# A change to a kernel

A Trainium2 kernel in raw Bass. Each change is traced through the code before it is run; then its result is given, and at the end why.

## The inputs

From the reference program:

~~~python
D_MODEL = 1024
BATCH = 1
SEQ = 1024
DEPTH = 1
DEC_BATCH = 1
DEC_SEQ = 64
PAST_LEN = 256
CHUNK = 64
Q_BLOCK = 128
MIX_WIDTH = D_MODEL
N_DIFF_HEADS = 4
DIFF_HEAD_DIM = 64
DIFF_WIDTH = N_DIFF_HEADS * 2 * DIFF_HEAD_DIM
N_DSA_HEADS = 8
N_DSA_KV_HEADS = 2
DSA_HEAD_DIM = 64
DSA_WIDTH = N_DSA_HEADS * DSA_HEAD_DIM
N_IDX_HEADS = 4
IDX_HEAD_DIM = 64
DSA_TOPK = 256
N_ATTN_HEADS = N_DIFF_HEADS + N_DSA_HEADS
NUM_BUCKETS = 32
MAX_DISTANCE = 256
D_FF = -(-8 * D_MODEL // (3 * 256)) * 256
IN_SIZES = (DIFF_WIDTH, DIFF_WIDTH, DIFF_WIDTH,
            DSA_WIDTH, N_DSA_KV_HEADS * DSA_HEAD_DIM, N_DSA_KV_HEADS * DSA_HEAD_DIM,
            N_IDX_HEADS * IDX_HEAD_DIM, IDX_HEAD_DIM, N_IDX_HEADS)
IN_WIDTH = sum(IN_SIZES)
RMS_EPS = 1e-6
NEG_INF = -1e30
kernel_name = "hymba_diffattn_dsa_streaming_step"
_drawn_inputs = setup_inputs
def setup_inputs(seed: int = 0) -> dict:
    key = jax.random.key(seed)
    ks = jax.random.split(key, 32)
    nrm = lambda k, s: jax.random.normal(k, s, dtype=jnp.float32)
    D = D_MODEL
    return {
        "x_prompt": nrm(ks[0], (BATCH, SEQ, D)),
        "x_sample": nrm(ks[1], (DEC_BATCH, DEC_SEQ, D)),
        "cache_diff_k": nrm(ks[2], (DEPTH, DEC_BATCH, PAST_LEN, N_DIFF_HEADS, 2 * DIFF_HEAD_DIM)),
        "cache_diff_v": nrm(ks[3], (DEPTH, DEC_BATCH, PAST_LEN, N_DIFF_HEADS, 2 * DIFF_HEAD_DIM)),
        "cache_dsa_k": nrm(ks[4], (DEPTH, DEC_BATCH, PAST_LEN, N_DSA_KV_HEADS, DSA_HEAD_DIM)),
        "cache_dsa_v": nrm(ks[5], (DEPTH, DEC_BATCH, PAST_LEN, N_DSA_KV_HEADS, DSA_HEAD_DIM)),
        "cache_dsa_kidx": nrm(ks[6], (DEPTH, DEC_BATCH, PAST_LEN, IDX_HEAD_DIM)),
        "c_prompt": nrm(ks[7], (BATCH, D)),
        "c_sample": nrm(ks[8], (DEC_BATCH, D)),
        "w_ada": nrm(ks[9], (DEPTH, D, 6 * D)) * (0.5 * D ** -0.5),
        "b_ada": nrm(ks[10], (DEPTH, 6 * D)) * 0.01,
        "g_pre_mix": 1.0 + 0.05 * nrm(ks[11], (DEPTH, D)),
        "g_post_mix": 1.0 + 0.05 * nrm(ks[12], (DEPTH, D)),
        "g_pre_ffn": 1.0 + 0.05 * nrm(ks[13], (DEPTH, D)),
        "g_post_ffn": 1.0 + 0.05 * nrm(ks[14], (DEPTH, D)),
        "w_in": nrm(ks[15], (DEPTH, D, IN_WIDTH)) * D ** -0.5,
        "lambda_q1": 0.1 * nrm(ks[16], (DEPTH, DIFF_HEAD_DIM)),
        "lambda_k1": 0.1 * nrm(ks[17], (DEPTH, DIFF_HEAD_DIM)),
        "lambda_q2": 0.1 * nrm(ks[18], (DEPTH, DIFF_HEAD_DIM)),
        "lambda_k2": 0.1 * nrm(ks[19], (DEPTH, DIFF_HEAD_DIM)),
        "g_subln": 1.0 + 0.05 * nrm(ks[20], (DEPTH, 2 * DIFF_HEAD_DIM)),
        "w_out": nrm(ks[21], (DEPTH, MIX_WIDTH, D)) * MIX_WIDTH ** -0.5,
        "w_gate_up": nrm(ks[22], (DEPTH, D, 2 * D_FF)) * D ** -0.5,
        "w_down": nrm(ks[23], (DEPTH, D_FF, D)) * D_FF ** -0.5,
        "rel_bias_table": 0.5 * nrm(ks[24], (NUM_BUCKETS, N_ATTN_HEADS)),
    }
def setup_inputs(seed=0):
    import zlib
    import numpy as np
    out = dict(_drawn_inputs(seed))
    spreads = {}
    factors = {'b_ada': 3.025,
     'g_post_mix': 3.801,
     'g_pre_ffn': 2.864,
     'g_post_ffn': 3.899,
     'g_subln': 4.458}
    for name, (base, spread) in spreads.items():
        noise = np.random.default_rng([zlib.crc32(name.encode()), seed]).standard_normal(out[name].shape)
        drawn = base * np.exp(spread * noise) if base else spread * noise
        out[name] = __import__('jax').numpy.asarray(drawn.astype(out[name].dtype))
    for name, factor in factors.items():
        out[name] = (out[name] * factor).astype(out[name].dtype)
    return out
~~~

## The kernel

This version passes the check below. Parts that the changes do not touch are left out, as marked.

~~~python
from contextlib import ExitStack
import math
import concourse.bass as bass
import numpy as np
from concourse import mybir
ALU = mybir.AluOpType
ACT = mybir.ActivationFunctionType
F32 = mybir.dt.float32
F32R = mybir.dt.float32r
BF16 = mybir.dt.bfloat16
ARENA = 207872
D = 1024
KB = D // 128
SEQ, DEC, PAST = 1024, 64, 256
TOK = SEQ + DEC
KEYS = SEQ + PAST + DEC
NT = 9
# ... lines 18 to 24 left out
BUCKETS, MAXD = 32, 256
NREL = 1152
CHUNKS = [(0, 352), (352, 352), (704, 384)]
BLOCKS = [("iq", 0, 2304, 128), ("ik", 0, 2560, 68), ("iq", 1, 2432, 128),
# ... lines 29 to 33 left out
NB = len(BLOCKS)
# ... lines 35 to 37 left out
ADA_W = 256
N_ADA = 6 * D // ADA_W
ADA_FIRST = 2 * D // ADA_W
def rows_of(t):
    return 128 if t < 8 else DEC
# ... lines 43 to 62 left out
LATE_POINTS = 3 * 13
def dots_tiles(b):
# ... lines 65 to 78 stand in the diff
NSTEPS = 8 * NT
SLOTS = NSTEPS + 3
# ... lines 81 to 93 left out
def late_parts(slot, point):
    at = 3 * slot + point
# ... lines 96 to 116 left out
def bias_row_onehot():
    rel = 127 - np.arange(NREL)
    nb = BUCKETS // 2
# ... lines 120 to 126 left out
def build(nc, I, O):
    ctx = ExitStack()
    with ctx:
        def sb(name, shape, dt=F32):
            return ctx.enter_context(nc.sbuf_tensor(name, shape, dt))
        def ps(name, cols, dt=F32):
            return ctx.enter_context(nc.psum_tensor(name, [128, cols], dt))
        def sem(name):
            return ctx.enter_context(nc.semaphore(name))
        ident = sb("ident", [128, 128])
        identb = sb("identb", [128, 128], BF16)
        cols = sb("cols", [128, 97])
        pick = sb("pick", [128, 2])
        modT = sb("modT", [128, 48, 2])
        scaleA = sb("scaleA", [128, 2, KB, 2])
# ... lines 142 to 145 left out
        lam = sb("lam", [128, 8])
        iwn = sb("iwn", [128, NT, NH_I])
        stat = sb("stat", [128, 64])
# ... lines 149 to 161 left out
        base = [0]
        arena = ctx.enter_context(nc.sbuf_tensor("arena", [128, ARENA // 4], F32))
        A0 = arena_offset(nc, arena)
        def place(name, shape, dt, off):
            size = int(np.prod(shape[1:])) * (2 if dt == BF16 else 4)
            assert off + size <= ARENA, (name, off + size)
            t = nc.alloc_sbuf_tensor_at(name, shape, dt, offset=A0 + off)
            base[0] = off + size
            return t
        def then(name, shape, dt=F32):
            return place(name, shape, dt, (base[0] + 31) // 32 * 32)
        kTp = place("kTp", [128, NH_D, SEQ], F32, 0)
        skDp = then("skDp", [128, 2, SEQ])
        vsbp_off = base[0]
        work = place("work", [128, WORK_N], F32, 45312)
        kTd = place("kTd", [128, NH_D, KEYS - SEQ], F32, ARENA - 7680)
        skDd = then("skDd", [128, 2, KEYS - SEQ])
# ... lines 179 to 202 stand in the diff
        rrow = then("rrow", [12, NREL])
        tab = then("tab", [BUCKETS, 12])
        scrap = place("scrap", [128, WORK_N], mybir.dt.uint8, 168448)
        vsbp = place("vsbp", [128, 8, 640], F32, vsbp_off)
        eq = place("eq", [128, 1024], BF16, 63488)
        scrap2 = place("scrap2", [128, 1024], mybir.dt.uint8, 63488)
# ... lines 209 to 229 left out
        base[0] = 116736
# ... lines 231 to 254 left out
        S = [ps(f"S{m}", 1024) for m in range(2)]
        T = [ps(f"T{m}", 512) for m in range(2)]
        PJW = ps("PJ", 1024)
        PJ = [PJW[:, 0:512], PJW[:, 512:1024]]
# ... lines 259 to 261 left out
        r_dram = nc.dram_tensor("r_scratch", [12, NREL], F32, kind="Internal").ap()
# ... lines 263 to 325 left out
        x2_stored = [sem(f"x2_stored{i}") for i in range(2)]
        ld_params = sem("ld_params")
# ... lines 328 to 335 stand in the diff
        t_filled = [sem(f"t_filled{i}") for i in range(2)]
        t_freed = [sem(f"t_freed{i}") for i in range(2)]
# ... lines 338 to 344 stand in the diff
        x_squared = sem("x_squared")
# ... lines 346 to 353 stand in the diff
        chunk_out = sem("chunk_out")
        nat_stored = [sem(f"nat_stored{i}") for i in range(2)]
        q_stored = [sem(f"q_stored{i}") for i in range(2)]
        r_made = sem("r_made")
        r_out = sem("r_out")
        r_stored = sem("r_stored")
        dots_done = sem("dots_done")
        relu_done = sem("relu_done")
# ... lines 362 to 370 stand in the diff
                    eng.wait_ge(lows[i], (count + 1 - i) // 2)
        def t_wait_free(eng, key):
            g = T_INDEX[key]
            if g >= 2:
                eng.wait_ge(t_freed[g % 2], g // 2)
            return T[g % 2]
        def t_wait_full(eng, key):
            g = T_INDEX[key]
            eng.wait_ge(t_filled[g % 2], g // 2 + 1)
            return T[g % 2]
        def t_wait_freed(eng, key):
            g = T_INDEX[key]
            eng.wait_ge(t_freed[g % 2], g // 2 + 1)
        def filled(key):
            return t_filled[T_INDEX[key] % 2]
        def freed(key):
            return t_freed[T_INDEX[key] % 2]
        def low_rows(eng, highs, lows, low, rows, high, t):
            r, c = rows_of(t), 128 * t
# ... lines 390 to 395 stand in the diff
            return [(0, c0, SEQ - c0), (SEQ - c0, SEQ + PAST, c0 + n - SEQ)]
        def keys_at(prompt, decode, part, h, k, n):
            return prompt[part, h, k:k + n] if k < SEQ else decode[part, h, k - SEQ:k - SEQ + n]
        def nat_source(b, t):
            kind, h, _, w = BLOCKS[b]
# ... lines 401 to 439 left out
        block = ctx.enter_context(nc.Block())
        @block.sync
        def _(sp):
# ... lines 443 to 458 stand in the diff
                _, _, c, n = BLOCKS[b]
                sp.dma_start(wraw[:, b % 2, :, 0:n], I["w_in"].rearrange("(k p) n -> p k n", p=128)
# ... lines 461 to 481 stand in the diff
                sp.dma_start(cachek[:, i, 512:640], I["c_sk"][r].rearrange("p h e -> p (h e)")
                             ).then_inc(ld_cache, 16)
                sp.dma_start(cachek[:, i, 640:704], I["c_ik"][r]).then_inc(ld_cache, 16)
            def store_nat(b):
                prompt, sample, w = nat_outputs(b)
                for q in range(3):
                    t_wait_freed(sp, ("nat", b, q))
# ... lines 489 to 491 left out
            sp.wait_ge(r_out, 3)
            sp.dma_start(r_dram, rrow[:, :]).then_inc(r_stored, 16)
# ... lines 494 to 497 left out
            for b in range(NB):
# ... lines 499 to 507 left out
                if b in QBLOCKS:
                    sp.wait_ge(chunk_out, 3 * (b + 1))
# ... lines 510 to 519 left out
            def load_e(e):
# ... lines 521 to 524 left out
                for p0, c0, c1 in bias_pieces(t):
                    src = bass.AP(tensor=r_dram.tensor, offset=j * NREL + (0 if t < 8 else 64) + p0 + c0,
                                  ap=[[1, 64], [1, c1 - c0]])
                    sp.dma_start(ering[p0:p0 + 64, e % 4, c0:c1], src).then_inc(ld_e[e % 4], 16)
            def load_tile(t):
# ... lines 530 to 534 left out
                if t < 8:
                    v = vsbp[:, t, :]
                    rows = slice(128 * t, 128 * t + 128)
# ... lines 538 to 548 left out
            for i in range(2):
                rows = slice(128 * i, 128 * i + 128)
# ... lines 551 to 572 left out
            def load_rows(t):
# ... lines 574 to 576 left out
                src = I["x_p"][128 * t:128 * (t + 1), :] if t < 8 else I["x_s"]
# ... lines 578 to 614 left out
            for part, rows in enumerate((slice(0, 128), slice(64, 128))):
                n = rows.stop - rows.start
                sp.dma_start(gate2[rows, part, :], g_dram[16 + 8 * part:24 + 8 * part, :]
                             .rearrange("(a k) c -> a (k c)", a=1).broadcast_to([n, D])).then_inc(ld_gate2, 16)
            sp.wait_ge(y_stored, 16 * NT)
        @block.gpsimd
        def _(pool):
# ... lines 622 to 628 left out
            pool.tensor_scalar(identn[:, :], identb[:, :], -NEG, None, ALU.mult).then_inc(consts, 1)
            pool.memset(csil[:, :, :], 0.0).then_inc(csil_zero, 1)
            for i in range(3):
                if i:
                    pool.wait_ge(pick_made, i)
                pool.tensor_tensor(pick[:, :], ident[:, 0:2] if i == 0 else pick[:, :],
                                   ident[:, 32 * i + 32:32 * i + 34], ALU.add).then_inc(pick_made, 1)
# ... lines 636 to 638 left out
            def rsqrt_mean(at, n, done, p0=0):
                r = at.shape[0]
                pool.tensor_scalar(at, at, 1.0 / n, EPS, ALU.mult, ALU.add).then_inc(pchain, 1)
                pchain_n[0] += 1
                pool.wait_ge(pchain, pchain_n[0])
                pool.tensor_tensor(at, at, minus_half[p0:p0 + r, :], ALU.pow).then_inc(done, 1)
            def low_w(b):
                pool.wait_ge(w_hi, b + 1)
# ... lines 647 to 663 stand in the diff
                pool.memset(target[:, 1, i:i + 1], float(2 * k - n - 1)).then_inc(targets_set, 1)
                pool.memset(target[:, 2, i:i + 1], float(n - k + 1)).then_inc(targets_set, 1)
            pool.memset(count[:, :], 0.0).then_inc(targets_set, 1)
            for b in range(2, NB):
                low_w(b)
            pool.wait_ge(chunk_done, 3 * NB)
# ... lines 670 to 734 left out
            def add_to_output(t):
                pool.wait_ge(y_scaled, t + 1)
                pool.dma_start(y_out(t), yacc[y_rows(t), t, :], accum_op=ALU.add).then_inc(y_stored, 16)
            for i in range(2):
                pool.wait_ge(x2_stored[i], 16 * ((NT + 1 - i) // 2))
            for t in range(NT):
                rows = y_rows(t)
                at = mss[rows, 0, t:t + 1]
                pool.wait_ge(y_mean, t + 1)
                pool.tensor_tensor(at, at, minus_half[rows, :], ALU.pow).then_inc(y_rms, 1)
# ... lines 745 to 748 left out
        @block.scalar
        def _(act):
            t_wait_freed(act, ("params",))
            act.wait_ge(csil_zero, 1)
            nc.scalar.activation(csil[:, :, 0:2], cols[:, 0:16].rearrange("p (g k) -> p k g", g=2), ACT.Silu
                                 ).then_inc(silu_done, 1)
# ... lines 755 to 773 stand in the diff
                for j in range(4):
                    k = 4 + j
                    last = nc.scalar.activation(dst[:, t % 2, k, 0:r], bank[:, 128 * j:128 * j + r], ACT.Identity,
# ... lines 777 to 803 stand in the diff
                if kind == "iq":
                    last = copy(iqT[:, h, c0:c0 + n])
                elif kind == "dk":
                    for o, k, m in key_pieces(c0, n):
                        last = copy(keys_at(kTp, kTd, slice(0, 128), h, k, m), o=o, m=m)
                elif kind in ("dq", "sq"):
                    if c == 0 and q_count[b] > 0:
                        act.wait_ge(q_stored[q_slot[b]], 16 * q_count[b])
                    last = copy(qst[:, q_slot[b], c0:c0 + n], scale=SCALE)
                else:
                    if kind in ("sk", "ik"):
                        for o, k, m in key_pieces(c0, n):
                            for half in range(2):
                                dst = slice(64 * half, 64 * half + 64)
                                if kind == "sk":
                                    for g in range(2):
                                        copy(keys_at(skDp, skDd, dst, g, k, m), slice(64 * g, 64 * g + 64), o, m)
                                else:
                                    copy(ikD[dst, k:k + m], slice(0, 64), o, m)
                    if c == 0:
                        prev = [p for p in NATURAL if p < b and BLOCKS[p][0] != "dk"]
                        if prev:
                            t_wait_full(act, ("nat", prev[-1], 2))
                    last = copy(vT[0:w, c0:c0 + n], slice(0, w))
# ... lines 828 to 848 stand in the diff
                        last = nc.scalar.activation(kTd[:, 2 * j + m, 0:PAST],
                                                    bank[:, 256 * m:256 * m + 256], ACT.Copy)
                    last.then_inc(freed(("cache", j)), 1)
                else:
                    for half in range(2):
# ... lines 854 to 858 left out
                    last.then_inc(freed(("cache", j)), 1)
            def nat_out(b):
                s = nat_slot[b]
                w = BLOCKS[b][3]
                for q in range(3):
                    bank = t_wait_full(act, ("nat", b, q))
# ... lines 865 to 872 left out
                    nc.scalar.activation(nat[0:r, s, 4 * q:4 * q + nt, 0:e], view[:, :, 0:e], ACT.Copy
                                         ).then_inc(freed(("nat", b, q)), 1)
            for b in range(NB):
                pairs = [(t, p) for t in dots_tiles(b) for p in range(2)]
                for c in range(4):
                    for t, p in pairs[c:c + 1]:
                        r, n = rows_of(t), nkeys(t)
                        for hh in range(2):
                            u = NH_I * (t - 2) + 2 * p + hh
                            act.wait_ge(dots_done, u + 1)
                            if u >= 2:
# ... lines 884 to 894 stand in the diff
            act.wait_ge(lam_ready, 1)
            nc.scalar.activation(lam[:, 2:4], lam[:, 0:2], ACT.Exp).then_inc(lam_ready, 1)
            act_copy = lambda out, in_, **kw: nc.scalar.activation(out, in_, ACT.Copy, **kw)
            def prob_out(s, m, q):
                t, _, r, _ = step(s)
                key = ("p", s, m, q)
                blocks = key_blocks(t)[4 * q:4 * q + 4]
                bank = t_wait_full(act, key)
# ... lines 903 to 910 left out
                last.then_inc(freed(key), 1)
            def pair_out(s):
                t, i, r, _ = step(s)
                act.wait_ge(pv_done, s + 1)
                act_copy(oT[t][:, i, 0:r], PJ[0][:, 0:r]).then_inc(o_read, 1)
            def head_out(s):
                t, i, r, _ = step(s)
                bank = t_wait_full(act, ("o", s))
                act_copy(oT[t][:, i, 0:r], bank[:, 0:r], scale=subln[:, 0:1]).then_inc(freed(("o", s)), 1)
# ... lines 920 to 930 left out
            def square_m(t):
# ... lines 932 to 935 left out
                nc.scalar.activation(msb[0:r, t % 2, :], OUT[t % 2][0:r, :], ACT.Square,
                                     accum_out=mss[0:r, 0, t:t + 1]).then_inc(m_squared, 1)
            def square_x2(t):
                r = rows_of(t)
                act.wait_ge(x2_ready, t + 1)
                nc.scalar.activation(xt[0:r, t % 2, :], msb[0:r, t % 2, :], ACT.Square,
                                     accum_out=mss[0:r, 1, t:t + 1]).then_inc(x2_squared, 1)
# ... lines 943 to 957 left out
            for slot in range(SLOTS):
# ... lines 959 to 968 left out
                if slot < NSTEPS:
                    _, _, r, n = step(slot)
                    for m in range(2):
                        act.wait_ge(biased, 2 * slot + m + 1)
                        p = sc[0:r, slot % 3, m, 0:n]
                        nc.scalar.activation(p, p, ACT.Exp, scale=-1.0, bias=nmax[0:r, slot % 4, m:m + 1],
                                             accum_out=rsum[0:r, slot % 4, m:m + 1]).then_inc(exp_done, 1)
# ... lines 976 to 1006 left out
            def ffn_act(g, more):
# ... lines 1008 to 1011 left out
                def high_hidden(u):
                    slot, c = divmod(u, 3)
                    c0, n = CHUNKS[c]
                    act.wait_ge(hv_ready, PAIRS + 6 * g + u + 1)
                    act_copy(ah[:, slot, c0:c0 + n], hv[:, u % 2, 0:n]).then_inc(a_hi, 1)
                for u in range(6):
# ... lines 1018 to 1021 left out
                    nc.scalar.activation(sg[:, u % 2, 0:n], S[u % 2][:, 0:n], ACT.Silu).then_inc(silu_out, 1)
# ... lines 1023 to 1030 left out
            for t in range(NT):
                rows = y_rows(t)
# ... lines 1033 to 1038 left out
        def _(dve):
            chain = [0]
            def link(ins):
                chain[0] += 1
                ins.then_inc(vchain, 1)
# ... lines 1044 to 1089 stand in the diff
            def counted(j, i, least_score):
                t = TOPK_TILES[i]
                r, n, o = rows_of(t), nkeys(t), WORK0[t]
                out = scrap[0:r, o:o + n] if j < PROJ_STEPS else scrap2[0:r, 0:n]
                ins = nc.vector.tensor_scalar(out, work[0:r, o:o + n], least_score, None, ALU.is_ge, ALU.add,
                                              accum_out=rows_at(count, i))
# ... lines 1096 to 1231 left out
            for slot in range(SLOTS):
# ... lines 1233 to 1238 left out
                for m in range(2):
                    if slot < NSTEPS:
# ... lines 1241 to 1251 left out
                        nc.vector.tensor_tensor_reduce(out=sc[0:r, s % 3, m, 0:n], in0=S[m][0:r, 0:n], in1=rev,
                                                       scale=-1.0, scalar=3.0e38, op0=ALU.add, op1=ALU.min,
                                                       accum_out=nmax[0:r, s % 4, m:m + 1]).then_inc(biased, 1)
# ... lines 1255 to 1327 left out
            def mean(t):
                at = mss[y_rows(t), 0, t:t + 1]
                dve.wait_ge(y_squared, t + 1)
                nc.vector.tensor_scalar(at, at, 1.0 / D, EPS, ALU.mult, ALU.add).then_inc(y_mean, 1)
            def finish(t):
                rows, g = y_rows(t), int(t == 8)
# ... lines 1334 to 1336 left out
                nc.vector.scalar_tensor_tensor(out=yacc[rows, t, :], in0=yacc[rows, t, :],
                                               scalar=mss[rows, 0, t:t + 1], in1=gate2[rows, g, :],
                                               op0=ALU.mult, op1=ALU.mult).then_inc(y_scaled, 1)
            def ffn_dve(g, last):
# ... lines 1341 to 1347 left out
                for u in range(18):
                    t, half = divmod(u, 2)
                    dve.wait_ge(y_done, 18 * g + u + 1)
                    at = yacc[:, t, 512 * half:512 * half + 512]
                    nc.vector.tensor_tensor(at, at, YB[u % 3][:, :], ALU.add).then_inc(y_added, 1)
# ... lines 1353 to 1362 left out
        @block.tensor
        def _(pe):
            pe.wait_ge(consts, 2)
# ... lines 1366 to 1385 stand in the diff
                r = rows_of(t)
                pe.wait_ge(xn_ready, t + 1)
                for half in range(2):
# ... lines 1389 to 1428 stand in the diff
                if u:
                    pe.wait_ge(relu_done, u)
                for o in range(0, n, 512):
                    m = min(512, n - o)
                    for hh in range(2):
                        part = slice(64 * hh, 64 * hh + 64)
                        last = pe.matmul(S[hh][0:r, o:o + m], iqT[part, p, 128 * t:128 * t + r],
# ... lines 1436 to 1443 stand in the diff
                    if j < 2:
                        h = 2 * j + m // 2
# ... lines 1446 to 1452 left out
            for b in range(NB):
                kind, _, _, w = BLOCKS[b]
                if b == 3:
                    pe.wait_ge(chunk_out, 9)
                pairs = [(t, p) for t in dots_tiles(b) for p in range(2)]
# ... lines 1458 to 1467 stand in the diff
                    pe.wait_ge(chunk_out, 3 * (v + 1))
                    for q in range(3):
# ... lines 1470 to 1472 left out
                            last = pe.transpose(bank[0:rows_of(t), o:o + wv], nat_source(v, t), ident[0:wv, 0:wv])
                        last.then_inc(filled(("nat", v, q)), 1)
# ... lines 1475 to 1483 stand in the diff
                         ).then_inc(filled(("gates",)), 1)
            def transpose_probs(key):
                _, s, m, q = key
# ... lines 1487 to 1491 left out
                bank = t_wait_free(pe, key)
                for j, (o, w) in enumerate(key_blocks(t)[4 * q:4 * q + 4]):
                    last = pe.transpose(bank[0:w, 128 * j:128 * j + r], sc[0:r, s % 3, m, o:o + w], ident[0:r, 0:r])
                last.then_inc(filled(key), 1)
            def scores(s):
# ... lines 1497 to 1508 left out
                for o, w in spans:
                    for m in range(2):
                        part = slice(64 * m, 64 * m + 64)
# ... lines 1512 to 1682 left out
def kernel(**inputs):
# ... lines 1684 to 1686 left out
    arrays, I, O = {}, {}, {}
    for name, arg, shape in INPUTS:
        arrays["in_" + name] = np.ascontiguousarray(inputs[arg]).reshape(shape)
        I[name] = nc.dram_tensor("in_" + name, shape, F32, kind="ExternalInput").ap()
    arrays["in_onehot"] = bias_row_onehot()
    I["onehot"] = nc.dram_tensor("in_onehot", (BUCKETS, NREL), F32, kind="ExternalInput").ap()
    for name, shape, _ in OUTPUTS:
        O[name] = nc.dram_tensor("out_" + name, shape, F32, kind="ExternalOutput").ap()
# ... lines 1695 to 1697 left out
~~~

## The check

Each version is built for the chip and then run in the instruction-level simulator with its race detector on. The run must end, and the outputs must be finite and agree with the reference within bounds. A version can fail by a data race, a semaphore race, a deadlock, NaN or inf, wrong values, a read of memory that it has not written, or a refusal by the build. The simulator fills memory that was never written with NaN and refuses most reads of bytes that still belong to an earlier tile. The race detector takes semaphore waits and drains, with what follows from them, as order. Queue order serves between TensorE's matmuls and transposes, except in the row-tile case below; on another engine it does not order a compute instruction's write after an earlier compute instruction's read, whatever the distance. It also counts as data races, when nothing orders them, two engines on one PSUM bank and 32-partition quadrant, reads included; two matmuls from different row tiles of one tiling mode into one bank and quadrant; and two Pool instructions in which different Q7 cores both read or both write the same 16 partitions, the cores being counted from each operand's start partition. A wait on an engine's compute instruction covers its earlier compute instructions. Most reads of SBUF or PSUM bytes last written under another tensor's name are refused, padding included.

## Change 1, to the kernel above

~~~diff
--- before.py
+++ after.py
@@ -65,14 +65,12 @@
     return [t for t in TOPK_TILES if b == 3 + (t - 2) // 2]
 def ada_after(b):
     return [ADA_FIRST + 2 * (b - 8), ADA_FIRST + 2 * (b - 8) + 1] if 8 <= b < 16 else []
-def ada_slot(j):
-    return j % 4 if j < ADA_FIRST else j % 2
+ADA_PAIRS = [(j, ADA_FIRST // 2 + j) for j in range(ADA_FIRST // 2)]
+FIRST_CHUNKS = [(0, 0), (0, 1), (0, 2), (1, 0), (1, 1)]
 def ada_turn(j):
-    same = [i for i in range(j) if ada_slot(i) == ada_slot(j)]
-    return len(same) + 1, (same[-1] if same else None)
+    return (j - ADA_FIRST) // 2 + 1, j - 2 if j >= ADA_FIRST + 2 else None
 LAST = NT - 1
 SPLIT_SLOT = 67
-EARLY = {5: 0, 8: 1}
 FGROUPS = FF // 256
 YBANKS = 3
 PAIRS = 2
@@ -179,24 +177,26 @@
         ada = place("ada", [128, 2, KB, ADA_W], F32, vsbp_off)
         vT = then("vT", [128, TOK])
         adarow = place("adarow", [128, ADA_W], F32, 63488)
-        csil = then("csil", [128, KB, 32])
+        xT = place("xT", [128, KB, TOK], F32, 0)
+        xsq = place("xsq", [128, D], F32, 40960)
+        csil = place("csil", [128, KB, 32], F32, 64512)
         hTh = place("hTh", [128, KB, TOK], F32R, 65536)
         hTl = then("hTl", [128, KB, TOK], F32R)
         wraw = then("wraw", [128, 2, KB, 128])
         wh = then("wh", [128, 2, KB, 128], F32R)
         wl = then("wl", [128, 2, KB, 128], F32R)
-        ada_more = place("ada_more", [128, 2, KB, ADA_W], F32, base[0] - 2 * 8 * KB * 128)
+        ada_first = [place(f"ada_first{j}", [128, KB, ADA_W], F32, (65536 if j < 4 else 100352) + 8 * TOK * (j % 4))
+                     for j in range(ADA_FIRST)]
+        base[0] = 159744
+        xin = place("xin", [128, NT, D], F32, 159744)
+        base[0] = 159744
         iqT = then("iqT", [128, 2, TOK])
         ikD = then("ikD", [128, KEYS])
-        late = base[0]
         qst = then("qst", [128, 2, TOK])
         relu = then("relu", [128, 2, 1024])
         nat = then("nat", [128, 2, NT, 128])
         assert base[0] <= ARENA - 7680
         prow = place("prow", [97, 128], F32, base[0] - 512)
-        vt = place("vt", [128, 2, KB, 128], F32, base[0] - 2 * NT * 128 * 4)
-        xin = place("xin", [128, 2, D], F32, late)
-        xn = then("xn", [128, 2, D])
         work_off = 45312
         cachek = place("cachek", [128, 2, 704], F32, work_off)
         onehot = then("onehot", [BUCKETS, NREL])
@@ -328,8 +328,9 @@
         ld_lam = sem("ld_lam")
         ld_tab = sem("ld_tab")
         ld_cache = sem("ld_cache")
-        ld_ada = [sem(f"ld_ada{i}") for i in range(4)]
-        ld_x = [sem(f"ld_x{i}") for i in range(2)]
+        ld_ada = [sem(f"ld_ada{j}") for j in range(ADA_FIRST)]
+        ld_more = [sem(f"ld_more{i}") for i in range(2)]
+        ld_x = [sem(f"ld_x{t}") for t in range(NT)]
         ld_w = [sem(f"ld_w{i}") for i in range(2)]
         consts = sem("consts")
         vchain = sem("vchain")
@@ -338,7 +339,7 @@
         silu_done = sem("silu_done")
         csil_zero = sem("csil_zero")
         pick_made = sem("pick_made")
-        mod_ready = sem("mod_ready")
+        x_modulated = sem("x_modulated")
         ada_used = sem("ada_used")
         ada_out = sem("ada_out")
         ada_cols = sem("ada_cols")
@@ -346,8 +347,8 @@
         xn_ready = sem("xn_ready")
         rms_ready = sem("rms_ready")
         pchain = sem("pchain")
-        hi_ready = sem("hi_ready")
-        lo_ready = [sem(f"lo_ready{i}") for i in range(2)]
+        x_hi = sem("x_hi")
+        x_lo = [sem(f"x_lo{i}") for i in range(2)]
         w_hi = sem("w_hi")
         w_lo = sem("w_lo")
         chunk_done = sem("chunk_done")
@@ -362,9 +363,12 @@
         score_acc = sem("score_acc")
         gates_ready = sem("gates_ready")
         g_stored = sem("g_stored")
-        def ada_in(j):
-            slot = ada_slot(j)
-            return ada[:, slot, :, :] if slot < 2 else ada_more[:, slot - 2, :, :]
+        def low_x(eng, k):
+            eng.wait_ge(x_hi, k + 1)
+            eng.tensor_tensor(hTl[:, k, :], xT[:, k, :], hTh[:, k, :].bitcast(F32), ALU.subtract
+                              ).then_inc(x_lo[k % 2], 1)
+        def chunk_bank(i):
+            return [PJ[0], PJ[1], S[0][:, 512:1024], S[1][:, 0:512], S[1][:, 512:1024]][i] if i < 5 else PJ[i % 2]
         def wait_lows(eng, lows, count):
             for i in range(2):
                 if (count + 1 - i) // 2:
@@ -390,6 +394,8 @@
             eng.wait_ge(highs, t + 1)
             eng.tensor_tensor(low[:, :, c:c + r], rows[:, t % 2, :, 0:r], high[:, :, c:c + r].bitcast(F32),
                               ALU.subtract).then_inc(lows[t % 2], 1)
+        def r_bank(i):
+            return (S[1][0:12, 0:384], S[1][0:12, 512:896], S[0][0:12, 512:896])[i]
         def key_pieces(c0, n):
             if c0 + n <= SEQ:
                 return [(0, c0, n)]
@@ -443,16 +449,17 @@
             for i, (name, r0, n) in enumerate(PARAM_ROWS):
                 sp.dma_start(prow[r0:r0 + n, :], I[name].rearrange("(r c) -> r c", c=128)).then_inc(ld_params, 16)
             def load_ada(j):
-                slot, last = ada_slot(j), ada_turn(j)[1]
-                if last is not None:
-                    sp.wait_ge(ada_used, last + 1)
-                sp.dma_start(ada_in(j), I["w_ada"].rearrange("(k p) n -> p k n", p=128)
-                             [:, :, ADA_W * j:ADA_W * (j + 1)]).then_inc(ld_ada[slot], 16)
+                if j < ADA_FIRST:
+                    to, ready = ada_first[j][:, :, :], ld_ada[j]
+                else:
+                    to, ready = ada[:, j % 2, :, :], ld_more[j % 2]
+                    if ada_turn(j)[1]:
+                        sp.wait_ge(ada_used, ada_turn(j)[1] + 1)
+                sp.dma_start(to, I["w_ada"].rearrange("(k p) n -> p k n", p=128)
+                             [:, :, ADA_W * j:ADA_W * (j + 1)]).then_inc(ready, 16)
             def load_x(t):
-                if t >= 2:
-                    sp.wait_ge(xn_ready, t - 1)
                 src = I["x_p"][128 * t:128 * (t + 1), :] if t < 8 else I["x_s"]
-                sp.dma_start(xin[0:rows_of(t), t % 2, :], src).then_inc(ld_x[t % 2], 16)
+                sp.dma_start(xin[0:rows_of(t), t, :], src).then_inc(ld_x[t], 16)
             def load_w(b):
                 if b >= 2:
                     sp.wait_ge(w_lo, b - 1)
@@ -461,21 +468,18 @@
                              [:, :, c:c + n]).then_inc(ld_w[b % 2], 16)
             load_x(0)
             load_x(1)
-            for j in range(4):
-                load_ada(j)
+            sp.dma_start(tab[:, :], I["tab"]).then_inc(ld_tab, 16)
+            sp.dma_start(onehot[:, :], I["onehot"]).then_inc(ld_tab, 16)
+            for t in range(2, NT):
+                load_x(t)
+            load_w(0)
+            load_w(1)
+            for pair in ADA_PAIRS:
+                for j in pair:
+                    load_ada(j)
             for i, name in enumerate(("lq1", "lk1", "lq2", "lk2")):
                 sp.dma_start(lamv[:, i, :], I[name].rearrange("(a n) -> a n", a=1).broadcast_to([128, DH])
                              ).then_inc(ld_lam, 16)
-            sp.dma_start(tab[:, :], I["tab"]).then_inc(ld_tab, 16)
-            sp.dma_start(onehot[:, :], I["onehot"]).then_inc(ld_tab, 16)
-            for j in range(4, ADA_FIRST):
-                load_ada(j)
-            for t in range(2, 4):
-                load_x(t)
-            load_w(0)
-            load_w(1)
-            for t in range(4, NT):
-                load_x(t)
             for i in range(2):
                 r = slice(128 * i, 128 * i + 128)
                 sp.dma_start(cachek[:, i, 0:512], I["c_dk"][r].rearrange("p h e -> p (h e)")).then_inc(ld_cache, 16)
@@ -647,17 +651,13 @@
                 n = BLOCKS[b][3]
                 pool.tensor_tensor(wl[:, b % 2, :, 0:n], wraw[:, b % 2, :, 0:n],
                                    wh[:, b % 2, :, 0:n].bitcast(F32), ALU.subtract).then_inc(w_lo, 1)
-            for t in range(3):
+            for t in range(NT):
                 pool.wait_ge(x_squared, t + 1)
                 rsqrt_mean(stat[0:rows_of(t), t:t + 1], D, rms_ready)
-            for t in range(NT):
-                if t + 3 < NT:
-                    pool.wait_ge(x_squared, t + 4)
-                    rsqrt_mean(stat[0:rows_of(t + 3), t + 3:t + 4], D, rms_ready)
-                if t % 2 == 0:
-                    low_rows(pool, hi_ready, lo_ready, hTl, vt, hTh, t)
-                if t < 2:
-                    low_w(t)
+            for b in range(2):
+                low_w(b)
+            for k in range(1, KB, 2):
+                low_x(pool, k)
             for i, t in enumerate(TOPK_TILES):
                 n, k = nkeys(t), kept(t)
                 pool.memset(target[:, 0, i:i + 1], float(k)).then_inc(targets_set, 1)
@@ -755,19 +755,23 @@
             nc.scalar.activation(subln[:, :], cols[:, 96:97], ACT.Copy, scale=1.0 - LAM_INIT).then_inc(silu_done, 1)
             def split_w(b):
                 act.wait_ge(ld_w[b % 2], 16 * (b // 2 + 1))
-                if b == 0:
-                    act.wait_ge(ada_used, ADA_FIRST)
                 if b >= 2:
                     act.wait_ge(chunk_done, 3 * (b - 1))
                 n = BLOCKS[b][3]
                 nc.scalar.activation(wh[:, b % 2, :, 0:n], wraw[:, b % 2, :, 0:n], ACT.Copy).then_inc(w_hi, 1)
             def square(t):
                 r = rows_of(t)
-                act.wait_ge(ld_x[t % 2], 16 * (t // 2 + 1))
+                act.wait_ge(ld_x[t], 16)
                 if t:
                     act.wait_ge(x_squared, t)
-                nc.scalar.activation(S[1][0:r, :], xin[0:r, t % 2, :], ACT.Square, accum_out=stat[0:r, t:t + 1]
+                nc.scalar.activation(xsq[0:r, :], xin[0:r, t, :], ACT.Square, accum_out=stat[0:r, t:t + 1]
                                      ).then_inc(x_squared, 1)
+            def turned_half(t):
+                key, r = ("x", t, 1), rows_of(t)
+                bank = t_wait_full(act, key)
+                nc.scalar.activation(xT[:, 4:8, 128 * t:128 * t + r],
+                                     bank[:, :].rearrange("p (j r) -> p j r", r=128)[:, :, 0:r], ACT.Copy
+                                     ).then_inc(freed(key), 1)
             def modulate_half(key, dst, norm, t):
                 g, r = int(t == 8), rows_of(t)
                 bank = t_wait_full(act, key)
@@ -777,27 +781,20 @@
                                                 scale=scaleA[:, norm, k, g:g + 1],
                                                 bias=modT[:, 24 * norm + k, g:g + 1])
                 last.then_inc(freed(key), 1)
-            def high_part(t):
-                r, c = rows_of(t), 128 * t
-                if t == 0:
-                    act.wait_ge(mod_ready, 1)
-                if t >= 2:
-                    act.wait_ge(lo_ready[t % 2], t // 2)
-                modulate_half(("x", t, 1), vt, 0, t)
-                for half in range(2):
-                    t_wait_freed(act, ("x", t, half))
-                nc.scalar.activation(hTh[:, :, c:c + r], vt[:, t % 2, :, 0:r], ACT.Copy).then_inc(hi_ready, 1)
-            def row_out(j):
-                act.wait_ge(ada_used, j + 1)
-                if j:
-                    act.wait_ge(ada_cols, j)
-                nc.scalar.activation(adarow[:, :], S[0][:, 512 * (j % 2):512 * (j % 2) + ADA_W], ACT.Copy
-                                     ).then_inc(ada_out, 1)
+            def high_x(k):
+                act.wait_ge(x_modulated, k + 1)
+                nc.scalar.activation(hTh[:, k, :], xT[:, k, :], ACT.Copy).then_inc(x_hi, 1)
+            def row_out(i):
+                act.wait_ge(ada_used, i + 1)
+                if i:
+                    act.wait_ge(ada_cols, i)
+                at = 512 * (i % 2) if i >= ADA_FIRST else 0
+                nc.scalar.activation(adarow[:, :], S[0][:, at:at + ADA_W], ACT.Copy).then_inc(ada_out, 1)
             def chunk_evac(b, c):
                 kind, h, _, w = BLOCKS[b]
                 c0, n = CHUNKS[c]
                 i = 3 * b + c
-                bank = PJ[i % 2]
+                bank = chunk_bank(i)
                 act.wait_ge(chunk_done, i + 1)
                 copy = lambda out, part=slice(0, 128), o=0, m=n, **kw: nc.scalar.activation(
                     out, bank[part, o:o + m], ACT.Copy, **kw)
@@ -828,21 +825,26 @@
                 last.then_inc(chunk_out, 1)
             square(0)
             square(1)
-            for j in range(ADA_FIRST):
-                row_out(j)
             for i in range(3):
                 act.wait_ge(r_made, i + 1)
-                nc.scalar.activation(rrow[:, 384 * i:384 * i + 384], PJ[0][0:12, 0:384], ACT.Copy
-                                     ).then_inc(r_out, 1)
+                nc.scalar.activation(rrow[:, 384 * i:384 * i + 384], r_bank(i), ACT.Copy).then_inc(r_out, 1)
+            square(2)
+            for t in range(NT):
+                if t + 3 < NT:
+                    square(t + 3)
+                turned_half(t)
             split_w(0)
             split_w(1)
-            for t in range(NT):
-                if t + 2 < NT:
-                    square(t + 2)
-                high_part(t)
-                if t in EARLY:
-                    chunk_evac(0, EARLY[t])
-            for j in range(3):
+            for i in range(len(ADA_PAIRS)):
+                row_out(2 * i)
+                row_out(2 * i + 1)
+                high_x(2 * i)
+                high_x(2 * i + 1)
+            for b, c in FIRST_CHUNKS:
+                chunk_evac(b, c)
+                if (b, c) == (0, 2):
+                    split_w(2)
+            def cache_out(j):
                 bank = t_wait_full(act, ("cache", j))
                 if j < 2:
                     for m in range(2):
@@ -884,11 +886,13 @@
                                 act.wait_ge(score_acc, u - 1)
                             nc.scalar.activation(relu[0:r, u % 2, 0:n], S[u % 2][0:r, 0:n], ACT.Relu, scale=SCALE
                                                  ).then_inc(relu_done, 1)
-                    if c < 3 and (b or c not in EARLY.values()):
+                    if c < 3 and (b, c) not in FIRST_CHUNKS:
                         chunk_evac(b, c)
+                    if c < 3 and b == 2:
+                        cache_out(c)
                 if b - 1 in NATURAL:
                     nat_out(b - 1)
-                if b + 2 < NB:
+                if b and b + 2 < NB:
                     split_w(b + 2)
                 for j in ada_after(b):
                     row_out(j)
@@ -1044,46 +1048,50 @@
                 dve.wait_ge(vchain, chain[0])
             bank = t_wait_full(dve, ("params",))
             nc.vector.tensor_copy(cols[:, :], bank[:, 0:97]).then_inc(freed(("params",)), 1)
+            def stats(t):
+                r = rows_of(t)
+                dve.wait_ge(rms_ready, t + 1)
+                nc.vector.tensor_scalar(xin[0:r, t, :], xin[0:r, t, :], stat[0:r, t:t + 1], None, ALU.mult
+                                        ).then_inc(xn_ready, 1)
+            def turned_half(t):
+                key, r = ("x", t, 0), rows_of(t)
+                bank = t_wait_full(dve, key)
+                nc.vector.tensor_copy(xT[:, 0:4, 128 * t:128 * t + r],
+                                      bank[:, :].rearrange("p (j r) -> p j r", r=128)[:, :, 0:r]
+                                      ).then_inc(freed(key), 1)
+            stats(0)
+            stats(1)
+            for t in range(NT):
+                if t + 2 < NT:
+                    stats(t + 2)
+                turned_half(t)
+            for half in range(2):
+                t_wait_freed(dve, ("x", NT - 1, half))
+            def modulated(i):
+                k = 2 * i
+                dve.wait_ge(ada_cols, 2 * i + 2)
+                for part in range(2):
+                    m = 8 * part + k
+                    link(nc.vector.tensor_tensor(
+                        modT[:, m:m + 2, :], S[0][:, 256 + 2 * m:256 + 2 * m + 4].rearrange("p (j g) -> p j g", g=2),
+                        cols[:, 48 + m:50 + m].rearrange("p (j a) -> p j a", a=1).broadcast_to([128, 2, 2]), ALU.add))
+                link(nc.vector.scalar_tensor_tensor(
+                    out=scaleA[:, 0, k:k + 2, :], in0=modT[:, 8 + k:10 + k, :], scalar=1.0,
+                    in1=cols[:, 16 + k:18 + k].rearrange("p (j a) -> p j a", a=1).broadcast_to([128, 2, 2]),
+                    op0=ALU.add, op1=ALU.mult))
+                for kk in (k, k + 1):
+                    for g, rows in enumerate((slice(0, SEQ), slice(SEQ, TOK))):
+                        last = nc.vector.tensor_scalar(xT[:, kk, rows], xT[:, kk, rows], scaleA[:, 0, kk, g:g + 1],
+                                                       modT[:, kk, g:g + 1], ALU.mult, ALU.add)
+                    last.then_inc(x_modulated, 1)
+                low_x(nc.vector, k)
+            for i in range(len(ADA_PAIRS)):
+                modulated(i)
             dve.wait_ge(ld_lam, 64)
             for i in range(2):
                 link(nc.vector.tensor_tensor_reduce(out=lamv[:, 2 * i, :], in0=lamv[:, 2 * i, :],
                                                     in1=lamv[:, 2 * i + 1, :], scale=1.0, scalar=0.0, op0=ALU.mult,
                                                     op1=ALU.add, accum_out=lam[:, i:i + 1]))
-            def stats(t):
-                r = rows_of(t)
-                dve.wait_ge(rms_ready, t + 1)
-                if t >= 2:
-                    t_wait_full(dve, ("x", t - 2, 1))
-                nc.vector.tensor_scalar(xn[0:r, t % 2, :], xin[0:r, t % 2, :], stat[0:r, t:t + 1], None, ALU.mult
-                                        ).then_inc(xn_ready, 1)
-            def modulate(t):
-                g, r = int(t == 8), rows_of(t)
-                if t >= 2:
-                    dve.wait_ge(lo_ready[t % 2], t // 2)
-                bank = t_wait_full(dve, ("x", t, 0))
-                for k in range(4):
-                    last = nc.vector.tensor_scalar(vt[:, t % 2, k, 0:r], bank[:, 128 * k:128 * k + r],
-                                                   scaleA[:, 0, k, g:g + 1], modT[:, k, g:g + 1],
-                                                   ALU.mult, ALU.add)
-                last.then_inc(freed(("x", t, 0)), 1)
-            dve.wait_ge(freed(("params",)), 1)
-            stats(0)
-            stats(1)
-            dve.wait_ge(ada_cols, ADA_FIRST)
-            link(nc.vector.tensor_tensor(modT[:, 0:16, :], PJ[1][:, 0:32].rearrange("p (j g) -> p j g", g=2),
-                                         cols[:, 48:64].rearrange("p (j a) -> p j a", a=1).broadcast_to([128, 16, 2]),
-                                         ALU.add))
-            link(nc.vector.scalar_tensor_tensor(
-                out=scaleA[:, 0, :, :], in0=modT[:, 8:16, :], scalar=1.0,
-                in1=cols[:, 16:24].rearrange("p (j a) -> p j a", a=1).broadcast_to([128, KB, 2]),
-                op0=ALU.add, op1=ALU.mult))
-            nc.vector.tensor_copy(lam[:, 6:7], lam[:, 0:1]).then_inc(mod_ready, 1)
-            for t in range(NT):
-                if t >= 1 and t + 1 < NT:
-                    stats(t + 1)
-                modulate(t)
-                if t and t % 2 == 0:
-                    low_rows(nc.vector, hi_ready, lo_ready, hTl, vt, hTh, t - 1)
             nc.vector.tensor_copy(lam[:, 4:5], lam[:, 0:1]).then_inc(lam_ready, 1)
             def rows_at(tile, i):
                 return tile[0:rows_of(TOPK_TILES[i]), i:i + 1]
@@ -1366,20 +1374,29 @@
             pe.wait_ge(ld_params, 16 * len(PARAM_ROWS))
             bank = t_wait_free(pe, ("params",))
             pe.transpose(bank[:, 0:97], prow[:, :], ident[0:97, 0:97]).then_inc(filled(("params",)), 1)
-            def ada_products(j):
-                pe.wait_ge(ld_ada[ada_slot(j)], 16 * ada_turn(j)[0])
-                if j >= 2:
+            def ada_products(j, i):
+                if j < ADA_FIRST:
+                    pe.wait_ge(ld_ada[j], 16)
+                    block, at = ada_first[j][:, :, :], 0
+                    if i:
+                        pe.wait_ge(ada_out, i)
+                    if i and i % 2 == 0:
+                        pe.wait_ge(x_modulated, i - 1)
+                else:
+                    pe.wait_ge(ld_more[j % 2], 16 * ada_turn(j)[0])
+                    block, at = ada[:, j % 2, :, :], 512 * (j % 2)
                     pe.wait_ge(ada_out, j - 1)
                 for k in range(KB):
                     q = 32 * (k % 4)
-                    last = pe.matmul(S[0][q:q + 32, 512 * (j % 2):512 * (j % 2) + ADA_W], csil[:, k, :],
-                                     ada_in(j)[:, k, :], start=(k < 4), stop=(k >= 4))
+                    last = pe.matmul(S[0][q:q + 32, at:at + ADA_W], csil[:, k, :], block[:, k, :],
+                                     start=(k < 4), stop=(k >= 4))
                 last.then_inc(ada_used, 1)
-            def ada_transposes(j):
-                pe.wait_ge(ada_out, j + 1)
+            def ada_transposes(j, n):
+                pe.wait_ge(ada_out, n + 1)
                 for i in range(ADA_W // 128):
                     nb = ADA_W // 128 * j + i
-                    out = PJ[1][:, 2 * nb:2 * nb + 2] if j < ADA_FIRST else S[1][:, 2 * (nb - 16):2 * (nb - 16) + 2]
+                    out = (S[0][:, 256 + 2 * nb:258 + 2 * nb] if j < ADA_FIRST
+                           else S[1][:, 2 * (nb - 16):2 * (nb - 16) + 2])
                     last = pe.matmul(out, adarow[:, 128 * i:128 * i + 128], pick[:, :], start=True, stop=True)
                 last.then_inc(ada_cols, 1)
             def transpose_x(t):
@@ -1389,40 +1406,48 @@
                     bank = t_wait_free(pe, ("x", t, half))
                     for j in range(4):
                         k = 4 * half + j
-                        last = pe.transpose(bank[:, 128 * j:128 * j + r], xn[0:r, t % 2, 128 * k:128 * k + 128],
+                        last = pe.transpose(bank[:, 128 * j:128 * j + r], xin[0:r, t, 128 * k:128 * k + 128],
                                             ident[0:r, 0:r])
                     last.then_inc(filled(("x", t, half)), 1)
+            pe.wait_ge(ld_tab, 32)
+            for i in range(3):
+                pe.matmul(r_bank(i), tab[:, :], onehot[:, 384 * i:384 * i + 384], start=True, stop=True
+                          ).then_inc(r_made, 1)
+            for t in range(NT):
+                transpose_x(t)
+            def chunk_rows(b, c, k):
+                c0, n = CHUNKS[c]
+                w = BLOCKS[b][3]
+                for p, (wp, hp) in enumerate(((wh, hTh), (wh, hTl), (wl, hTh))):
+                    last = pe.matmul(chunk_bank(3 * b + c)[0:w, 0:n], wp[:, b % 2, k, 0:w], hp[:, k, c0:c0 + n],
+                                     start=(k == 0 and p == 0), stop=(k == KB - 1 and p == 2))
+                if k == KB - 1:
+                    last.then_inc(chunk_done, 1)
+            def first_chunks(i, which):
+                for k in (2 * i, 2 * i + 1):
+                    pe.wait_ge(x_lo[k % 2], i + 1)
+                for b, c in which:
+                    for k in (2 * i, 2 * i + 1):
+                        chunk_rows(b, c, k)
+            def chunk(b, c):
+                i = 3 * b + c
+                if c == 0:
+                    pe.wait_ge(w_lo, b + 1)
+                pe.wait_ge(chunk_out, {5: 1, 6: 0}.get(i, i - 2) + 1)
+                for k in range(KB):
+                    chunk_rows(b, c, k)
             pe.wait_ge(silu_done, 1)
             pe.wait_ge(pick_made, 3)
-            for j in range(ADA_FIRST):
-                ada_products(j)
-                if j:
-                    ada_transposes(j - 1)
-            ada_transposes(ADA_FIRST - 1)
-            pe.wait_ge(ld_tab, 32)
-            for i in range(3):
-                if i:
-                    pe.wait_ge(r_out, i)
-                pe.matmul(PJ[0][0:12, 0:384], tab[:, :], onehot[:, 384 * i:384 * i + 384], start=True, stop=True
-                          ).then_inc(r_made, 1)
-            def chunk(b, c):
-                c0, n = CHUNKS[c]
-                i, w = 3 * b + c, BLOCKS[b][3]
-                if b == 0:
-                    wait_lows(pe, lo_ready, -(-(c0 + n) // 128))
-                if c == 0:
-                    pe.wait_ge(w_lo, b + 1)
-                if i >= 2:
-                    pe.wait_ge(chunk_out, i - 1)
-                for k in range(KB):
-                    for p, (wp, hp) in enumerate(((wh, hTh), (wh, hTl), (wl, hTh))):
-                        last = pe.matmul(PJ[i % 2][0:w, 0:n], wp[:, b % 2, k, 0:w], hp[:, k, c0:c0 + n],
-                                         start=(k == 0 and p == 0), stop=(k == KB - 1 and p == 2))
-                last.then_inc(chunk_done, 1)
-            for t in range(NT):
-                transpose_x(t)
-                if t in EARLY:
-                    chunk(0, EARLY[t])
+            for i, pair in enumerate(ADA_PAIRS):
+                for part, j in enumerate(pair):
+                    ada_products(j, 2 * i + part)
+                    if i:
+                        if i == 1 and part == 0:
+                            pe.wait_ge(w_lo, 2)
+                            pe.wait_ge(r_out, 3)
+                        first_chunks(i - 1, FIRST_CHUNKS[2:] if part else FIRST_CHUNKS[:2])
+                    ada_transposes(j, 2 * i + part)
+            first_chunks(len(ADA_PAIRS) - 1, FIRST_CHUNKS)
             def dots(t, p):
                 r, n, k0 = rows_of(t), nkeys(t), key0(t)
                 u = NH_I * (t - 2) + 2 * p
@@ -1436,8 +1461,9 @@
                                          ikD[part, k0 + o:k0 + o + m], start=True, stop=True)
                         if o + m == n:
                             last.then_inc(dots_done, 1)
-            pe.wait_ge(ld_cache, 96)
-            for j in range(3):
+            def turn_cache(j):
+                if j == 0:
+                    pe.wait_ge(ld_cache, 96)
                 bank = t_wait_free(pe, ("cache", j))
                 for m in range(4):
                     i = m % 2
@@ -1458,10 +1484,12 @@
                 for c in range(4):
                     for pair in pairs[c:c + 1]:
                         dots(*pair)
-                    if c < 3 and (b or c not in EARLY.values()):
+                    if c < 3 and (b, c) not in FIRST_CHUNKS:
                         chunk(b, c)
+                    if c < 3 and b == 2:
+                        turn_cache(c)
                 for j in ada_after(b - 1)[1:]:
-                    ada_transposes(j)
+                    ada_transposes(j, j)
                 if b - 1 in NATURAL:
                     v = b - 1
                     wv = BLOCKS[v][3]
@@ -1475,9 +1503,9 @@
                 for j in ada_after(b):
                     if j == ADA_FIRST:
                         pe.wait_ge(relu_done, NH_I * len(TOPK_TILES))
-                    ada_products(j)
+                    ada_products(j, j)
                 for j in ada_after(b)[:1]:
-                    ada_transposes(j)
+                    ada_transposes(j, j)
             pe.wait_ge(gates_ready, 1)
             bank = t_wait_free(pe, ("gates",))
             pe.transpose(bank[0:32, 0:128], gates[:, :, :, :].rearrange("p a g k -> p (a g k)"), ident[:, :]
~~~

### Trace

1. Hunks in order.
 - Helpers: `ADA_PAIRS` = (0,4),(1,5),(2,6),(3,7); `FIRST_CHUNKS` added; `ada_slot`, `EARLY` go; `ada_turn` serves j >= 8.
 - Arena: new `xT`, `xsq`, eight `ada_first`, nine-row `xin`; `vt`, `xn`, `ada_more` go.
 - Semaphores: `ld_ada[8]`, `ld_more`, `ld_x[9]`, `x_modulated`, `x_hi`, `x_lo`.
 - `low_x`, `chunk_bank` (five banks), `r_bank` (three banks).
 - Sync: no wait for x or the first ada loads; new order.
 - Pool: all rsqrt, `low_w` 0 and 1, `low_x` for odd k.
 - ACT: `square` to `xsq`, `turned_half`, `high_x`, `row_out` at column 0, early `split_w(2)`, `cache_out` at b == 2.
 - DVE: in-place `stats`, `turned_half`, `modulated`, even `low_x`.
 - PE: r products first, transposes, ada pairs mixed with chunk products, cache at b == 2.

2. Do the bytes fit? `xT` is 8*1088*4 = 34816, 0..34816. `xsq` is 40960..45056. `adarow` is 63488..64512, `csil` 64512..65536. `hTh` 65536..100352, `hTl` ..135168, `wraw` ..143360, `wh` ..151552, `wl` ..159744. `xin` is 36864 bytes, ..196608. The later tiles run iqT 168448, ikD 173824, qst 182528, relu 190720, nat 199936, under 200192. `prow` starts at 199424, above `xin`. `cachek` starts at 45312, and `tab` ends at 60208. Space fits.

3. `ada_first[j]` takes 8192 bytes at stride 8704, exactly two k rows of hTh or hTl. Slot 3 ends at 99840, slot 7 at 134656, short of `wraw`. Can `high_x(0)` overwrite weights still in use? ACT has passed `ada_used` >= 1 and 2 in `row_out(0)` and `row_out(1)`, so products of blocks 0 and 4 are complete. `low_x` follows through `x_hi`. Pair 3 covers k = 6,7 after `ada_used` 8. The overlay is ordered.

4. x input. `square(t)` waits its own load. Pool waits `x_squared`, DVE waits `rms_ready`, and then scales `xin` in place; PE waits `xn_ready`. The DVE write after ACT's read is therefore ordered, and the DMA's arrival carries along. `xsq` is rewritten only after `act.wait_ge(x_squared, t)`.

5. Could ACT and DVE starve each other? ACT issues square 0,1, the r copies, square 2, then square(t+3) before `turned_half(t)`. DVE does stats(t+2) before its half t. At t = 0 it needs square 2, already issued; at t = 6, square 8, issued at ACT's t = 5. The r copies need only `ld_tab` and PE. No cycle.

6. Completeness of `xT`: t = 8 writes 1024:1088, and only columns 0:64 of each turned block are read. DVE then waits both halves of tile 8 freed, which gathers ACT's earlier copies. The removed wait on the params release matters for `cols`: the DVE reads its own earlier write. With params as bank use 0 and x uses following, the final T[0] wait includes that first release; its program position also puts transposes and counted releases between. The printed lines do not show T_INDEX itself, but the same semaphore cannot reach the later threshold without its earlier uses.

7. PSUM bank S[0] first half: rows at 0:256, columns at 256:288. Products start and finish before the turned columns are written, so `start=True` clears no open group. For a PSUM bank the Trainium skill says such a start clears bits over the bank and keeps data, so older columns remain readable. Does DVE's read meet PE? At i = 2 PE waits `x_modulated` 1, at i = 4 waits 3, at i = 6 waits 5. Each first increment of a pair follows its linked PSUM reads. At odd i DVE still waits for `ada_cols` 2i'+2 of that pair. ACT's read is held apart by `ada_out` i and, for transposes, `ada_out` n+1. No collision remains there.

8. Column numbers: pair 1 writes nb = 2,3 and 10,11; `modulated(1)` reads m = 2 and 10, at 260 and 276. `scaleA` uses `cols` 18:20. `link` waits `vchain`, so the pointer scalars are not stale. Values agree.

9. Ring across engines in pair 0: PE products 0, ACT row 0, PE columns, products 4, row 1, columns (`ada_cols` 2), DVE modulates k = 0 and waits `x_hi` 1; ACT high 0 answers. Then DVE... k = 1's modulation precedes `low_x`, so `x_modulated` reaches 2 without it. Pool turns k = 1 after `x_hi` 2. PE's i = 1 waits `ada_out` 2, `x_modulated` 1, then `w_lo` 2, `r_out` 3, both `x_lo` >= 1. ACT's split_w 0,1 precede its row copies and Pool's low_w precede its low_x. It moves on; the last pair needs `x_lo` >= 4, four odd and four even increments.

10. Five open groups use PJ0, PJ1, S0 second, S1 first, S1 second: one bank each, start only at k 0, p 0. r results used three of these; `r_out` 3 frees them first. `chunk_done` rises in order 0..4 at k = 7. `split_w(2)` waits 3, when block 0 is finished with wh[0]. `load_w(2)` waits `w_lo` 1.

11. `chunk` waits: i = 5 on PJ1 waits chunk_out 2; i = 6 on PJ0 waits 1; i = 7 waits 6, after 5; i = 8 waits 7. The first dots wait `chunk_out` 9, freeing the S banks. ACT issues split_w(2) once, then from b = 1 split_w(3). Counts agree.

12. Reuse of `xin` by iqT: ACT writes after chunk_done, itself after PE's transposes and, through x_squared, ACT's reads. vT over `xsq` follows the same chain. kTp over `xT` starts with blocks after chunk_done, which implies both engines' low_x reads.

13. Cache: PE and ACT both place key j at b == 2 after chunk c, before block 1's nat transposes, and before dots at b = 3 lead to `work` writes. T order remains x, cache, nat. Each side agrees.

14. `ada` at 24576..40960 overlaps `xT`. `load_ada(8)` has no last-use wait now. Its call stands in left-out lines; products 8 and 9 belong to b = 8. The loop's printed `sp.wait_ge(chunk_out, 3 * (b + 1))` for Q blocks would order it behind the xT readers if the load follows any of them. The position is not visible, so no fault can be shown. For j = 10, `ada_used` 9 and `ld_more[0]` 32 are right.

15. `nc.vector.wait_ge` is a proper engine call; `low_x` uses SBUF operands of equal partition start, legal on Pool and DVE. Left-out users of deleted names cannot be checked.

16. No fault follows from the printed lines. The riskiest new access is `high_x` and `low_x` over the ada weights, closed by `act.wait_ge(ada_used, i + 1)`; the open remainder is the load of block 8 onto `xT`. A pass is forecast, with a data race there as the main alternative.

Verdict before the run: it passes the check (chance of passing: 80 in 100).

### Result

The version passed the check. It also gave the right result on a Trainium2 chip.

## Why change 1 passed

A near version failed with a data race:

~~~text
PsumBankConflict: PSUM bank conflict (core 0): DVE READ(S0) and the earlier PE WRITE(S0) both use PSUM bank 0, partitions 0-31, and nothing orders them: the earlier instruction is PE instruction #101 and engine DVE is only synchronized with PE instructions through #96.
Prior Instruction I-5666 :  PE Matmult out=[dt.float32@S0_set:[[1024, 32], [1, 256]]] in=[dt.float32@ada_first1_66_set+1024:[[2048, 128], [1, 256]], dt.float32@csil_59_set+128:[[256, 128], [1, 32]]] start_tensor_calc=False stop_tensor_calc=True tile_size=(128, 32) tile_position=(0, 0) 
[cut]
~~~

From that version to this one:

~~~diff
--- before.py
+++ after.py
@@ -1381,4 +1381,6 @@
                     if i:
                         pe.wait_ge(ada_out, i)
+                    if i and i % 2 == 0:
+                        pe.wait_ge(x_modulated, i - 1)
                 else:
                     pe.wait_ge(ld_more[j % 2], 16 * ada_turn(j)[0])
~~~

The easiest break was bank 0 of `S[0]`. `row_out` copies columns 0:256. `modulated(i)` reads the turned columns from `S[0][:, 256 + 2 * m:256 + 2 * m + 4]`, in 256:288 of the same bank. At `ada_products(j, 2)` the wait `pe.wait_ge(ada_out, i)` reaches 2, which covers ACT's copies but not DVE's reads.

This version adds `pe.wait_ge(x_modulated, i - 1)` at i = 2, 4 and 6, with values 1, 3 and 5. Each is the first increment of the pair just turned. It follows that pair's linked PSUM reads, since `link` waits `vchain`. At odd i, DVE cannot start the new pair's reads, because it waits `ada_cols` 2i'+2, the pair's second transpose.

The near version lacked exactly that wait. Its message names a DVE read of S0 against PE's write from `ada_first1` at +1024, which is k = 4 of block 1, the first product of pair 1. DVE was synchronized only through PE #96, not #101. The reader is therefore likely `modulated(0)`.

The rule, from the check and the message, is that two engines on one PSUM bank and 32-partition quadrant need an order, even on disjoint columns. The Trainium skill's page on PSUM agrees and describes a hardware error. The near version on a chip is not run.

The trace in hindsight. The forecast was right. Step 7 decided it: it lists `x_modulated` 1, 3 and 5, ties them to the DVE reads, and covers odd i by `ada_cols`. 

Step 16 ranked the overlay of the ada weights as the riskiest access, though the near failure lay at step 7's place. The pass settles, for the simulator, the load of block 8 onto `xT` in step 14, whose call is in left-out lines. It also settles the `T_INDEX` order assumed in steps 6 and 13, and the unseen users of deleted names in step 15.

To carry over. When a change puts a second engine's results into a PSUM bank that a matmul loop keeps rewriting, check that the next matmul waits for every reader of that bank and quadrant, not only for the reader of the columns it overwrites.
